# A change to a kernel

A Trainium2 kernel in raw Bass. Each change is traced through the code before it is run; then its result is given, and at the end why.

## The inputs

From the reference program:

~~~python
D_MODEL = 1024
BATCH = 1
SEQ = 1024
DEPTH = 1
DEC_BATCH = 8
DEC_SEQ = 1
PAST_LEN = 2048
PAGE_SIZE = 128
MLA_HEADS = 8
MLA_Q_RANK = 256
MLA_KV_RANK = 128
MLA_NOPE_DIM = 64
MLA_ROPE_DIM = 32
MLA_V_DIM = 64
MLA_LATENT = MLA_KV_RANK + MLA_ROPE_DIM
DIL_PATTERNS = ((128, 1), (512, 4), (2048, 16))
DIL_GROUP_HEADS = 4
DIL_HEADS = DIL_GROUP_HEADS * len(DIL_PATTERNS)
DIL_HEAD_DIM = 64
D_FF = 2816
ROPE_THETA = 10000.0
RMS_EPS = 1e-6
Q_BLOCK = 128
N_BRANCHES = 2
IN_SPLITS = (MLA_Q_RANK, MLA_KV_RANK, MLA_ROPE_DIM,
             DIL_HEADS * DIL_HEAD_DIM, DIL_HEADS * DIL_HEAD_DIM, DIL_HEADS * DIL_HEAD_DIM,
             N_BRANCHES * D_MODEL)
IN_COLS = sum(IN_SPLITS)
kernel_name = "mla_dilated_gated_macaron_step"
~~~

The reference program's inputs, by name, type and shape:

~~~text
x_prompt: float32 [1, 1024, 1024]
x_sample: float32 [8, 1, 1024]
cache_mla: float32 [1, 160, 128, 160]
cache_win0: float32 [1, 8, 128, 2, 4, 64]
cache_win1: float32 [1, 8, 512, 2, 4, 64]
cache_win2: float32 [1, 8, 2048, 2, 4, 64]
page_table: int32 [8, 16]
norm_ffn1: float32 [1, 1024]
ffn1_w_gate: float32 [1, 1024, 2816]
ffn1_w_up: float32 [1, 1024, 2816]
ffn1_w_down: float32 [1, 2816, 1024]
norm_mix: float32 [1, 1024]
w_in: float32 [1, 1024, 4768]
b_gate: float32 [1, 2048]
mla_q_norm: float32 [1, 256]
mla_kv_norm: float32 [1, 128]
mla_w_uq: float32 [1, 256, 768]
mla_w_uk: float32 [1, 128, 8, 64]
mla_w_uv: float32 [1, 128, 8, 64]
w_o_mla: float32 [1, 512, 1024]
w_o_dil: float32 [1, 256, 1024]
w_out: float32 [1, 1024, 1024]
norm_ffn2: float32 [1, 1024]
ffn2_w_gate: float32 [1, 1024, 2816]
ffn2_w_up: float32 [1, 1024, 2816]
ffn2_w_down: float32 [1, 2816, 1024]
norm_final: float32 [1024]
~~~

## The kernel

This version passes the check below. Parts that the changes do not touch are left out, as marked.

~~~python
from contextlib import ExitStack
import numpy as np
import concourse.bass as bass
from concourse import mybir
F32 = mybir.dt.float32
F32R = mybir.dt.float32r
BF16 = mybir.dt.bfloat16
U16 = mybir.dt.uint16
I32 = mybir.dt.int32
ALU = mybir.AluOpType
ACT = mybir.ActivationFunctionType
AX = mybir.AxisListType.X
P = 128
# ... lines 14 to 16 left out
NS = 8
TOK = SEQ + NS
PAST = 2048
# ... lines 20 to 28 left out
GH = 4
# ... lines 30 to 32 left out
MH = 8
NPG = PAST // P
LAT = 160
MSCALE = float(96 ** -0.5)
DSCALE = float(HD ** -0.5)
# ... lines 38 to 42 left out
U_MIX = U_GATE + 16
# ... lines 44 to 47 left out
RAW = 2
# ... lines 49 to 59 left out
NREC = 8
class Tally:
    def __init__(self, sem):
        self.sem, self.k = sem, 0
    def by(self, instruction):
        instruction.then_inc(self.sem, 1)
        self.k += 1
        return self.k
def build(nc, io):
    with ExitStack() as ctx:
        def sem(name):
            return ctx.enter_context(nc.semaphore(name))
        def sb(name, shape, dt=F32):
            return ctx.enter_context(nc.sbuf_tensor(name, shape, dt))
        rope_m = sb("rope_m", [P, TOK])
        gains = sb("gains", [P, N_GAIN])
        ident = sb("ident", [P, P])
# ... lines 77 to 83 stand in the diff
        bias_col = sb("bias_col", [P, 2])
        st_negm = sb("st_negm", [P, 8])
        st_max = sb("st_max", [P, 8])
        st_den = sb("st_den", [P, 8])
        st_rden = sb("st_rden", [P, 8])
        qs_all = sb("qs_all", [P, MH, NS])
        samp = sb("samp", [P, 4 * NG, NS])
        ckv_s = sb("ckv_s", [P, NS])
        kr_s = sb("kr_s", [32, NS])
        osd = sb("osd", [P, 2, NS])
        m32 = sb("m32", [P, 3, TW])
        base = (nc.sbuf_base + 31) // 32 * 32
        ARENA = 197856
        sb("arena", [P, (ARENA + 32) // 4])
        def at(offset, name, shape, dt=F32):
            n = 4
            for s in shape[1:]:
                n *= s
            assert offset % 32 == 0 and offset + n <= ARENA, (name, offset, n)
            return nc.alloc_sbuf_tensor_at(name, shape, dt, offset=base + offset)
# ... lines 104 to 140 left out
        v_pair = [at(24704, "v_pair0", [P, 8, P]), at(57472, "v_pair1", [P, 8, P])]
        probsT = [at(28800, "probsT0", [P, 2, 6, 256]), at(41088, "probsT1", [P, 2, 8, 256])]
        probs = [at(61568, "probs0", [P, 1024]), at(74304, "probs1", [P, 1024])]
# ... lines 144 to 169 stand in the diff
        u_d = at(73984, "u_d", [NS * GH, 3, NG * HD])
        n_d = at(76288, "n_d", [NS * GH, 16])
        qk_n = at(76352, "qk_n", [NS * GH, NG * HD])
# ... lines 173 to 194 left out
        ps = ctx.enter_context(nc.psum_tensor("ps", [P, 8, 512], F32))
# ... lines 196 to 262 left out
        dec_landed = sem("dec_landed")
        x_kept = sem("x_kept")
        x_back = sem("x_back")
# ... lines 266 to 279 stand in the diff
        dd_v = sem("dd_v")
        dd_act = sem("dd_act")
        dd_pool = sem("dd_pool")
# ... lines 283 to 320 left out
        def add_square(eng, V, q, t, m):
# ... lines 322 to 332 left out
            V.tensor_tensor(acc[:, tile(t)], other, sq[:, e % 4, 0:w], ALU.add).then_inc(acc_done, 1)
        def lower(eng, V, q, t, m):
            e = KD * t + m
            eng.wait_ge(u_hi_done, 24 * q + e + 1)
            V.tensor_tensor(u_lo[:, m, tile(t)], xn[:, e % 3, 0:TILES[t][1]], u_hi[:, m, tile(t)].bitcast(F32),
                            ALU.subtract).then_inc(u_ready, 1)
        def group_tile(g, n):
            s, per = STRIDE[g], SEQ // P // STRIDE[g]
            first = n // per + (n % per) * P * s
# ... lines 342 to 370 left out
        def filler(S):
            i, s = divmod(S, 16)
            j = None
            first = 4 if i == 0 else 0
            if i < 3 and first <= s < first + 10:
                j = 10 * (i + 1) + s - first
# ... lines 377 to 380 left out
                           4: (4 * i - 1, (6, 7))})
            k, kbs = pv.get(s, (None, ()))
            return j, k, kbs
# ... lines 384 to 389 stand in the diff
        V_SLOT = [U_V % RING, (U_V + 1) % RING, (U_V + 2) % RING, (U_V + 3) % RING]
        def by_sequence(z):
            return z.rearrange("p (b x) -> p b x", x=136)[:, :, 0:MH].rearrange("p b h -> p h b")
        DD_N, DD_T, DD_X, DD_P, DD_LAST = 8, 9, 10, 11, 12
        DD_PARTS = {DD_LAST: range(0, 3), DD_LAST + 2: range(3, 6), DD_LAST + 4: range(6, NS)}
# ... lines 395 to 399 left out
        def _(sp):
# ... lines 401 to 403 left out
            def shift_window(g, first, n):
# ... lines 405 to 443 left out
            for p in range(4):
# ... lines 445 to 449 left out
                with sp.Fori(0, NPG) as j:
                    for k in range(2):
                        page = sp.value_load(pages[0:1, bass.ds(2 * j + (2 * NPG * p + k), 1)], min_val=0,
# ... lines 453 to 470 left out
            sp.wait_ge(latn_read, NS)
            for b in range(NS):
                sp.dma_start(q_b[:, b], io["q_nat"][b:b + 1].to_broadcast([P, NG * 256])).then_inc(kvd_landed[b], 16)
# ... lines 474 to 524 left out
            first = U_MIX + RAW + KD
            with sp.Fori(0, N1) as i:
                for k in range(4):
                    sp.wait_ge(split_done, 4 * i + (first + k - RAW + 1))
# ... lines 529 to 533 left out
            with sp.Fori(0, n_loop) as i:
                for k in range(4):
                    sp.wait_ge(split_done, 4 * i + (first + k - RAW + 1))
# ... lines 537 to 548 left out
        def _(pool):
            def split_unit(n, s, landed, used, to=None):
# ... lines 551 to 554 left out
                nc.gpsimd.tensor_tensor(hi, raw[:, s % RAW], zero[:].to_broadcast([P, UW]),
                                        ALU.add).then_inc(w_hi_done, 1)
                pool.wait_ge(w_hi_done, n + 1)
                nc.gpsimd.tensor_tensor(lo, raw[:, s % RAW], hi.bitcast(F32), ALU.subtract).then_inc(split_done, 1)
            nc.gpsimd.memset(zero[:], 0.0).then_inc(cleared, 1)
# ... lines 560 to 593 left out
            assert U_GATE % RING == 0 and (U_V - 2) % RING == 0
            assert (U_PROJ + 2) % RING == 0 and U_MIX % RING == 0 and U_FFN2 % RING == 0
            for i in range(4):
# ... lines 597 to 599 left out
                nc.gpsimd.tensor_tensor(pw_hi[:], pw_raw[:], zero[:].to_broadcast([P, PW]),
                                        ALU.add).then_inc(pw_hi_done, 1)
                pool.wait_ge(pw_hi_done, i + 1)
                nc.gpsimd.tensor_tensor(pw_lo[:], pw_raw[:], pw_hi[:].bitcast(F32),
                                        ALU.subtract).then_inc(pw_split, 1)
            pool.wait_ge(pv_ready, 16)
# ... lines 606 to 616 stand in the diff
                if b >= 2:
                    pool.wait_ge(dd_v, b - 1)
                nc.gpsimd.tensor_tensor(qk_d[:, b % 2], kv_d[:, :, b, 0:256],
                                        q_b[:, b].rearrange("p (g c) -> p g c", g=NG), ALU.mult).then_inc(dd_pool, 1)
# ... lines 621 to 626 left out
        def _(pe):
            mm = nc.tensor.matmul
            def mm3(out, wh, wl, xh, xl, start, stop):
                a = mm(out, wh, xh, start=start, stop=False)
                mm(out, wh, xl, start=False, stop=False)
                return a, mm(out, wl, xh, start=False, stop=stop)
            def norm(q, t):
# ... lines 634 to 636 left out
                mm(ps[:, t, 0:TILES[t][1]], ones[:], acc[:, tile(t)], start=True, stop=True).then_inc(ss_ready, 1)
# ... lines 638 to 814 left out
            def scores(S):
# ... lines 816 to 823 left out
                for a in range(0, n + 1, 4):
                    w = min(4, n + 1 - a) * P
                    bank = 2 * (S % 2) + a // 4
# ... lines 827 to 880 left out
                    transposes(S - 1)
            values(14, (4, 5))
            transposes(N_MLA - 1)
# ... lines 884 to 901 stand in the diff
            pe.wait_ge(dec_landed, 32)
            pe.wait_ge(qs_kept, 10)
            for h in range(MH):
# ... lines 905 to 951 stand in the diff
                    pe.wait_ge(dd_v, N_DDS)
                    for g in range(NG):
                        last = nc.tensor.transpose(DD_S[g], s_d[:, g], ident[:])
                    dd.by(last)
                if s == DD_P:
                    pe.wait_ge(dd_v, N_DDP)
                    for g in range(NG):
                        last = nc.tensor.transpose(ps[:, 6, 256 + g * 32:256 + (g + 1) * 32], p_d[:, g],
                                                   ident[0:32, 0:32])
                    dd.by(last)
                if s in DD_PARTS:
                    pe.wait_ge(go_kept, s - 2)
                    pe.wait_ge(dd_v, N_DDP + 1)
                    first, end = GH * DD_PARTS[s][0], GH * (DD_PARTS[s][-1] + 1)
# ... lines 966 to 977 left out
            def gscores(s):
# ... lines 979 to 987 left out
                for j in (0, 2, 1, 3):
                    h = SLOT_HEAD[j]
                    rows = slice(64 * (h % 2), 64 * (h % 2) + 64)
# ... lines 991 to 993 left out
                for half in range(2):
                    out = ps[:, 2 * (s % 2) + half, :].rearrange("p (j c) -> p j c", j=2)[:, :, 0:w]
                    last = mm(out, identb[:], mask.unsqueeze(1).to_broadcast([P, 2, w]), start=False, stop=True,
                              skip_group_check=True)
# ... lines 998 to 1065 left out
            for m in range(KD):
# ... lines 1067 to 1069 left out
                for t in range(NT):
                    j = NT * m + t
                    bank = 2 * ((j + 2) % 3)
# ... lines 1073 to 1108 left out
        def _(act):
# ... lines 1110 to 1123 left out
            def upper(q, t, m):
                if q < 3:
                    e = KD * t + m
                    act.wait_ge(xn_done, 24 * q + e + 1)
                    A(u_hi[:, m, tile(t)], xn[:, e % 3, 0:TILES[t][1]], ACT.Copy).then_inc(u_hi_done, 1)
# ... lines 1129 to 1170 left out
            def hidden(f, c, par, p):
                for t in range(NT):
# ... lines 1173 to 1181 left out
                    A(h_hi[:, par, c, tile(t)], h32[:, b, 0:w], ACT.Copy).then_inc(h_hi_done, 1)
# ... lines 1183 to 1198 left out
            for t in range(NT):
                for c in range(2):
                    act.wait_ge(proj_ready, 2 * t + c + 1)
                    A(cq[:, c, tile(t)], ps[:, 3 * c + t, 0:TILES[t][1]], ACT.Copy).then_inc(act_read, 1)
            for c in range(2, N_CHUNK):
                if c == 3:
                    continue
                for t in range(NT):
                    w = TILES[t][1]
                    act.wait_ge(proj_ready, 3 * c + t + 1)
                    bank = 3 * (c % 2) + t
                    if c == 2:
                        A(ckv[:, tile(t)], ps[:, bank, 0:w], ACT.Copy).then_inc(act_read, 1)
# ... lines 1212 to 1243 left out
            for k in range(2):
                for t in range(NT):
# ... lines 1246 to 1249 left out
                    bank = t if k == 0 else (3, 0, 1)[t]
# ... lines 1251 to 1267 left out
            for k in range(2):
                A(cq_hi[:, k], cq[:, k], ACT.Copy).then_inc(c_hi_done, 1)
            A(ckv_hi[:], ckv[:], ACT.Copy).then_inc(c_hi_done, 1)
            act.wait_ge(c_ready, 2)
            def rope_rows(par, h, r):
                A(kT[par][h][r:r + 32], kr[64:96, 0:SEQ], ACT.Copy).then_inc(kT_rope, 1)
# ... lines 1274 to 1276 left out
            A(ckv_s[:], ckv[:, SEQ:TOK], ACT.Copy).then_inc(kT_rope, 1)
            A(kr_s[:], kr[64:96, SEQ:TOK], ACT.Copy).then_inc(kT_rope, 1)
            P0 = 3 * N_CHUNK
            A0 = n_act_read(15, 2)
            for i in range(4):
                for k in range(4):
# ... lines 1283 to 1287 left out
                    for t in range(NT):
                        w = TILES[t][1]
                        act.wait_ge(proj_ready, 12 * i + (P0 + 3 * k + t + 1))
                        A(stage[:, slot, tile(t)], ps[:, 3 * (k % 2) + t, 0:w], ACT.Sigmoid,
                          bias=bias_col[:, k % 2:k % 2 + 1]).then_inc(act_read, 1)
# ... lines 1293 to 1295 left out
            def projected(j):
# ... lines 1297 to 1299 left out
                bank = (7 if i > 0 else 6 + e if e < 2 else 6 if e == 8 else e - 2)
                act.wait_ge(pj_ready, j + 1)
                if e < 2:
                    A(kT[i % 2][0][0:64, 512 * e:512 * e + 512], ps[0:64, bank, :], ACT.Copy).then_inc(pj_act, 1)
                elif e < 8:
                    h, t = divmod(e - 2, NT)
                    A(qT[i % 2][h][0:64, tile(t)], ps[0:64, bank, 0:TILES[t][1]], ACT.Copy).then_inc(pj_act, 1)
# ... lines 1307 to 1309 left out
            def exponential(S):
# ... lines 1311 to 1315 left out
                A(probs[S % 2][:, 0:w], ps[:, 2 * (S % 2):2 * (S % 2) + 2, :].rearrange("p a c -> p (a c)")[:, 0:w],
                  ACT.Exp, bias=st_negm[:, S % 8:S % 8 + 1], scale=MSCALE,
                  accum_out=st_den[:, S % 8:S % 8 + 1]).then_inc(probs_done, 1)
            def copy_odd(S):
# ... lines 1320 to 1322 left out
                for gr in GROUP_OF[s]:
                    if gr % 2:
# ... lines 1325 to 1328 left out
                        A(probsT[k % 2][:, h, a:a + w, (n % 2) * P:(n % 2) * P + P],
                          ps[:, 5, 0:w * P].rearrange("p (k c) -> p k c", k=w), ACT.Copy).then_inc(pT_odd, 1)
# ... lines 1331 to 1359 left out
            act.wait_ge(pT_ready, 24 * 4)
            act.dma_start(wukT[:], io["wukT"]).then_inc(dec_landed, 16)
            act.dma_start(wuv[:], io["wuv"]).then_inc(dec_landed, 16)
# ... lines 1363 to 1388 stand in the diff
            def dsampled(s):
                if s == DD_X:
                    act.wait_ge(dd_v, N_DDX)
                    for g in range(NG):
                        dda.by(A(p_d[:, g], DD_S[g], ACT.Exp, bias=n_d[:, 5:6], scale=DSCALE,
                                 accum_out=n_d[:, 6 + g:7 + g]))
                    dda.by(A(n_d[:, 10:13], n_d[:, 0:3], ACT.Exp, bias=n_d[:, 5:6], scale=DSCALE,
                             accum_out=n_d[:, 9:10]))
            def gcopy_odd(s):
# ... lines 1398 to 1400 left out
                A(gprobsT[:, s % 2, 512:1024].rearrange("p (j c) -> p j c", j=2)[:, :, 0:w],
                  ps[:, 5, :].rearrange("p (j c) -> p j c", j=2)[:, :, 0:w], ACT.Copy).then_inc(gT_odd, 1)
            act.wait_ge(om_done, OM_ALL)
            for s in range(24):
# ... lines 1405 to 1408 left out
                for j in range(GH):
                    last = A(gprobs[:, s % 2, 256 * j:256 * j + w],
                             ps[:, 2 * (s % 2) + j // 2, 256 * (j % 2):256 * (j % 2) + w], ACT.Exp,
                             bias=rec[:, s % NREC, 256 + j:257 + j], scale=DSCALE,
                             accum_out=rec[:, s % NREC, 260 + j:261 + j])
# ... lines 1414 to 1418 left out
            A(wgt[:], wgt[:], ACT.Exp).then_inc(cb_act, 1)
            for k in range(4):
                half, c = divmod(k, 2)
                act.wait_ge(oa_ready, k + 1)
                A(od_hi[:, c, half * 512:half * 512 + 512], ps[:, 2 * c + half, :], ACT.Copy).then_inc(od_hi_done, 1)
            A(od_hi[:, :, SEQ:TOK], osd[:], ACT.Copy).then_inc(od_hi_done, 1)
            for j in range(NT * KD):
                m, t = divmod(j, NT)
                act.wait_ge(merged, j + 1)
                A(m_hi[:, m, tile(t)], m32[:, j % 3, 0:TILES[t][1]], ACT.Copy).then_inc(m_hi_done, 1)
# ... lines 1429 to 1432 left out
        def _(dve):
            V = nc.vector
            def reciprocal(q, t):
                dve.wait_ge(std_done, 3 * q + t + 1)
                V.reciprocal(rstd[:, tile(t)], rstd[:, tile(t)]).then_inc(r_done, 1)
            def normalize(q, t, m):
# ... lines 1439 to 1446 left out
                V.scalar_tensor_tensor(dst, x[:, m, tile(t)], gains[:, G_NORM[q] + m:G_NORM[q] + m + 1],
                                       rstd[:, tile(t)], ALU.mult, ALU.mult).then_inc(xn_done, 1)
# ... lines 1449 to 1475 left out
            def hidden(f, c, par, between=None):
                for t in range(NT):
# ... lines 1478 to 1483 left out
                    V.tensor_tensor(h32[:, b, 0:w], ps[:, 3 + t, 0:w], silu[:, b, 0:w], ALU.mult).then_inc(h_mul, 1)
# ... lines 1485 to 1487 left out
                    V.tensor_tensor(h_lo[:, par, c, tile(t)], h32[:, b, 0:w], h_hi[:, par, c, tile(t)].bitcast(F32),
                                    ALU.subtract).then_inc(h_ready, 1)
            def add_down_block(p, j, m, t):
                dve.wait_ge(down_ready, 24 * p + (j + 2))
                V.scalar_tensor_tensor(x[:, m, tile(t)], ps[:, 6 + j % 2, 0:TILES[t][1]], 0.5, x[:, m, tile(t)],
                                       ALU.mult, ALU.add).then_inc(down_evac, 1)
# ... lines 1494 to 1511 left out
            for c in range(3, N_CHUNK):
                for t in range(NT):
                    w = TILES[t][1]
                    bank = 3 * (c % 2) + t
# ... lines 1516 to 1577 left out
            for k in range(3):
                dve.wait_ge(c_hi_done, k + 1)
                src, hi, lo = ((cq[:, k], cq_hi[:, k], cq_lo[:, k]) if k < 2 else (ckv[:], ckv_hi[:], ckv_lo[:]))
                V.tensor_tensor(lo, src, hi.bitcast(F32), ALU.subtract).then_inc(c_ready, 1)
            def projected(j):
# ... lines 1583 to 1585 left out
                bank = (7 if i > 0 else 6 + e if e < 2 else 7 if e == 9 else e - 2)
                dve.wait_ge(pj_ready, j + 1)
                if e < 2:
                    V.tensor_copy(kT[i % 2][1][0:64, 512 * e:512 * e + 512], ps[64:128, bank, :]).then_inc(pj_dve, 1)
                elif e < 8:
                    h, t = divmod(e - 2, NT)
                    V.tensor_tensor(qT[i % 2][h][64:128, tile(t)], ps[64:128, bank, 0:TILES[t][1]],
                                    rope_m[64:128, tile(t)], ALU.mult).then_inc(pj_dve, 1)
                    if t == NT - 1:
                        dve.wait_ge(pj_act, pj_act_count(j))
                        dve.wait_ge(pj_dve, pj_dve_count(j))
                        V.tensor_copy(qs_all[:, 2 * i + h], qT[i % 2][h][:, SEQ:TOK]).then_inc(qs_kept, 1)
# ... lines 1598 to 1600 left out
            def row_max(S):
# ... lines 1602 to 1604 left out
                V.tensor_reduce(st_max[:, S % 8:S % 8 + 1],
                                ps[:, 2 * (S % 2):2 * (S % 2) + 2, :].rearrange("p a c -> p (a c)")[:, 0:w],
                                axis=AX, op=ALU.max).then_inc(max_done, 1)
# ... lines 1608 to 1610 left out
            def scale(S):
# ... lines 1612 to 1614 left out
                V.reciprocal(st_rden[:, S % 8:S % 8 + 1], st_den[:, S % 8:S % 8 + 1]).then_inc(rden_done, 1)
# ... lines 1616 to 1630 left out
            def om_lower(k):
# ... lines 1632 to 1634 left out
                V.tensor_tensor(om_lo[:, i, cols], ps[:, OM_BANK[k], 0:256],
                                om_hi[:, i, cols].bitcast(F32), ALU.subtract).then_inc(om_done, 1)
# ... lines 1637 to 1640 left out
            for S in range(N_MLA):
                if S < N_MLA - 1:
                    row_max(S + 1)
                scale(S)
# ... lines 1645 to 1648 left out
                    projected(j)
                if pv_ends(S) is not None:
                    om_lower(pv_ends(S))
            om_lower(14)
# ... lines 1653 to 1709 stand in the diff
            d = Tally(dd_v)
            def dsampled(s):
                if s < NS:
                    dve.wait_ge(dd_pool, s + 1)
                    d.by(V.tensor_reduce(s_d[:, :, s * GH:(s + 1) * GH],
                                         qk_d[:, s % 2].rearrange("p g (h e) -> p g h e", h=GH), axis=AX, op=ALU.add))
                if s == DD_N:
                    dve.wait_ge(qd_landed, 16 * 3)
                    n = d.by(V.tensor_tensor(qk_n[:], u_d[:, 0], u_d[:, 1], ALU.mult))
                    dve.wait_ge(dd_v, n)
                    d.by(V.tensor_reduce(n_d[:, 0:3], qk_n[:].rearrange("p (g e) -> p g e", g=NG), axis=AX,
                                         op=ALU.add))
                    assert d.k == N_DDS
# ... lines 1723 to 1754 left out
            def gmax(s):
# ... lines 1756 to 1760 left out
                V.tensor_reduce(st_max[:, 4 * (s % 2):4 * (s % 2) + 4],
                                ps[:, 2 * (s % 2):2 * (s % 2) + 2, :].rearrange("p a (j c) -> p (a j) c", j=2)[:, :, 0:w],
                                axis=AX, op=ALU.max).then_inc(gmax_done, 1)
# ... lines 1764 to 1841 left out
            def mlower(j):
                m, t = divmod(j, NT)
                dve.wait_ge(m_hi_done, j + 1)
                V.tensor_tensor(m_lo[:, m, tile(t)], m32[:, j % 3, 0:TILES[t][1]], m_hi[:, m, tile(t)].bitcast(F32),
                                ALU.subtract).then_inc(m_ready, 1)
            for j in range(NT * KD):
                m, t = divmod(j, NT)
                w = TILES[t][1]
                bank = 2 * ((j + 2) % 3)
# ... lines 1851 to 1864 left out
                V.tensor_tensor(m32[:, j % 3, 0:w], y_mla, gated[:, 0:w], ALU.add).then_inc(merged, 1)
# ... lines 1866 to 1938 left out
def bf16_bits(a):
    return (a.astype(np.float32).view(np.uint32) >> 16).astype(np.uint16)
def tables():
    pos = np.concatenate([np.arange(SEQ), np.full(NS, PAST)]).astype(np.float32)
    def angles(dim):
        half = dim // 2
        inv = np.power(np.float32(10000.0), -np.arange(half, dtype=np.float32) * np.float32(2.0) / np.float32(dim))
        a = (pos[None, :] * inv[:, None].astype(np.float32)).astype(np.float32)
        return np.cos(a), np.sin(a)
    c, s = angles(HD)
    rope_c = np.concatenate([c, c, c, c])
    rope_s = np.concatenate([-s, s, -s, s])
    c, s = angles(32)
    rope_m = np.concatenate([c, c, -s, s] * 2)
# ... lines 1953 to 1959 stand in the diff
            "ident": np.eye(P, dtype=f), "ones": np.ones((P, P), f),
            "identb": bf16_bits(np.eye(P))}
SCRATCH = {
    "q_T": (NG, 2, P, SEQ), "gates": (16, P, TOK), "x_mid": (P, KD * TOK), "rec": (NG, SEQ, 264), "q_nat": (NS, NG * 256),
# ... lines 1964 to 1969 left out
def kernel(**inputs):
    import concourse.bacc as bacc
    from concourse.bass_utils import run_bass_kernel_spmd
    w = {k: np.asarray(v) for k, v in inputs.items()}
# ... lines 1974 to 2002 left out
    rows = np.concatenate([out["ckv_T"], out["kr_T"]]).T
# ... lines 2004 to 2014 left out
~~~

## The check

Each version is built for the chip and then run in the instruction-level simulator with its race detector on. The run must end, and the outputs must be finite and agree with the reference within bounds. A version can fail by a data race, a semaphore race, a deadlock, NaN or inf, wrong values, a read of memory that it has not written, or a refusal by the build. The simulator fills memory that was never written with NaN and refuses most reads of bytes that still belong to an earlier tile.

## Change 1, to the kernel above

~~~diff
--- before.py
+++ after.py
@@ -77,7 +77,7 @@
         ones = sb("ones", [P, P])
         identb = sb("identb", [P, P], BF16)
         masks = sb("masks", [P, 3 * P], BF16)
-        seq_mask = sb("seq_mask", [NS * MH, NS])
+        seq_mask = sb("seq_mask", [P, 2, NS])
         eps = sb("eps", [P, 1])
         zero = sb("zero", [P, 1])
         pages = sb("pages", [1, NS * NPG], I32)
@@ -144,26 +144,22 @@
         om_hi = at(82560, "om_hi", [P, 4, TOK], F32R)
         om_lo = at(99072, "om_lo", [P, 4, TOK], F32R)
         latn = at(115616, "latn", [P, NS * NPG, LAT])
-        lt_hi = at(24576, "lt_hi", [P, 4, 512], F32R)
-        lt_lo = at(32768, "lt_lo", [P, 4, 512], F32R)
-        krm = at(40960, "krm", [96, 4, 512], F32R)
-        kr_nat = at(49152, "kr_nat", [P, 2, NPG, 96])
-        z_hi = at(61440, "z_hi", [P, NS * 136], F32R)
-        z_lo = at(65792, "z_lo", [P, NS * 136], F32R)
-        z_rope = at(70144, "z_rope", [96, NS * 136], F32R)
+        lt = at(24576, "lt", [P, 8, 512])
+        krT = at(40960, "krT", [P, 8, P])
+        dprobs = at(45056, "dprobs", [P, 2, PAST])
+        kr_nat = at(45056, "kr_nat", [P, NS, NPG * 32])
+        dprobsT = at(24576, "dprobsT", [P, 2, NPG, P])
+        qabs = at(61440, "qabs", [P, NS, 32])
+        q_rope = at(62464, "q_rope", [P, NS, 32])
+        olat_n = at(63488, "olat_n", [P, 2, P])
+        olat = at(64512, "olat", [P, NS, 32])
+        s_new = at(65536, "s_new", [P, 2, NS])
+        s_newT = at(65600, "s_newT", [NS, 2, P])
+        ckv_nat = at(66624, "ckv_nat", [NS, P])
+        s_tmp = at(67136, "s_tmp", [P, 2, NS])
+        s_stat = at(67200, "s_stat", [P, 2, 8])
         wukT = at(74496, "wukT", [64, MH * P])
         wuv = at(78592, "wuv", [P, MH * 64])
-        qabs = at(80640, "qabs", [P, NS, MH])
-        q_rope = at(80896, "q_rope", [32, NS, MH])
-        s_tmp = at(81152, "s_tmp", [NS * MH, NS])
-        s_stat = at(81184, "s_stat", [NS * MH, 8])
-        s_new = at(81216, "s_new", [NS * MH, NS])
-        s_newT = at(81248, "s_newT", [NS, NS * MH])
-        ckv_nat = at(81504, "ckv_nat", [NS, P])
-        olat = at(82016, "olat", [P, NS, MH])
-        dprobs = at(24576, "dprobs", [NS * MH, PAST])
-        dprobsT = at(32768, "dprobsT", [P, NPG, NS * MH])
-        olatT = at(36864, "olatT", [MH, NS * P])
         kv_d = at(115616, "kv_d", [P, NG, NS, 512])
         q_b = at(164768, "q_b", [P, NS, NG * 256])
         qk_d = at(189344, "qk_d", [P, 2, NG, 256])
@@ -266,14 +262,17 @@
         latn_landed = [sem(f"latn_landed{s}") for s in range(NS // 2)]
         kr_packed = sem("kr_packed")
         lt_ready = sem("lt_ready")
-        lt_hi_done = sem("lt_hi_done")
-        lt_lo_done = sem("lt_lo_done")
-        lat_read = sem("lat_read")
+        lt_act = sem("lt_act")
+        lt_dve = sem("lt_dve")
         latn_read = sem("latn_read")
         q_zeroed = sem("q_zeroed")
+        dsc_ready = sem("dsc_ready")
+        dT_ready = sem("dT_ready")
+        dT_act = sem("dT_act")
+        dT_dve = sem("dT_dve")
         dm_pe = sem("dm_pe")
+        dm_act = sem("dm_act")
         dm_v = sem("dm_v")
-        dm_act = sem("dm_act")
         kvd_landed = [sem(f"kvd_landed{b}") for b in range(NS)]
         qd_landed = sem("qd_landed")
         dd_pe = sem("dd_pe")
@@ -384,6 +383,9 @@
         def pv_ends(S):
             _, k, kbs = filler(S)
             return k if k is not None and kbs[-1] == 2 * (k % 4) + 1 else None
+        DM_QABS, DM_SN, DM_NEG, DM_S_NEW, DM_RDEN, DM_NEW_T, DM_SCALED, DM_OLAT = 1, 3, (6, 12), (7, 15), (9, 17), (14, 18), 20, 21
+        DMP_QABS, DMP_SN, DMP_NEW_T, DMP_OLAT_T, DMP_OS = 1, 2, (3, 4), 5, 6
+        DMA_ROPE, DMA_EXP, DMA_OS = 4, (6, 8), (9, 10)
         def latent_slot(b):
             return (b + NS // 2) % NS
         GSTEPS = [(g, n) for g in range(NG) for n in range(8)]
@@ -606,11 +608,9 @@
             for b in range(NS):
                 if b % 2 == 0:
                     pool.wait_ge(latn_landed[b // 2], 16 * 2 * NPG)
-                if b >= 2:
-                    pool.wait_ge(lt_ready, 4 * (b - 1))
-                nc.gpsimd.tensor_tensor(kr_nat[:, b % 2].rearrange("p n (c f) -> p n c f", c=3),
-                                        latn[:, latent_slot(b) * NPG:(latent_slot(b) + 1) * NPG, P:LAT].unsqueeze(2).to_broadcast([P, NPG, 3, 32]),
-                                        zero[:].unsqueeze(2).unsqueeze(3).to_broadcast([P, NPG, 3, 32]), ALU.add
+                nc.gpsimd.tensor_tensor(kr_nat[:, b].rearrange("p (n f) -> p n f", f=32),
+                                        latn[:, latent_slot(b) * NPG:(latent_slot(b) + 1) * NPG, P:LAT],
+                                        zero[:].unsqueeze(2).to_broadcast([P, NPG, 32]), ALU.add
                                         ).then_inc(kr_packed, 1)
             for b in range(NS):
                 pool.wait_ge(kvd_landed[b], 64)
@@ -884,18 +884,79 @@
             values(15, range(8))
             dm = Tally(dm_pe)
             def latents_T(u):
-                b, k = divmod(u, 4)
-                if k == 0 and b % 2 == 0:
+                quad, q = divmod(u, 4)
+                r, k = divmod(quad, 4)
+                b = 4 * r + q
+                if k == 0 and q % 2 == 0:
                     pe.wait_ge(latn_landed[b // 2], 16 * 2 * NPG)
                 if k == 0:
                     pe.wait_ge(kr_packed, b + 1)
                 if u >= 2:
-                    pe.wait_ge(lt_lo_done, 2 * (u - 1))
+                    pe.wait_ge(lt_act, u - 1)
+                    pe.wait_ge(lt_dve, u - 1)
+                first = latent_slot(b) * NPG + 4 * k
                 for j in range(4):
-                    page = 4 * k + j
-                    nc.tensor.transpose(ps[:, 4 + u % 2, j * P:(j + 1) * P], latn[:, latent_slot(b) * NPG + page, 0:P], ident[:])
-                    last = nc.tensor.transpose(ps[0:96, 6 + u % 2, j * P:(j + 1) * P], kr_nat[:, b % 2, page], ident[:])
-                last.then_inc(lt_ready, 1)
+                    nc.tensor.transpose(ps[:, 4 + u % 2, j * P:(j + 1) * P], latn[:, first + j, 0:P], ident[:])
+                nc.tensor.transpose(ps[:, 6 + u % 2, 0:P], kr_nat[:, b, k * P:(k + 1) * P], ident[:]
+                                    ).then_inc(lt_ready, 1)
+            def decode_scores(quad):
+                r, k = divmod(quad, 4)
+                pe.wait_ge(lt_act, 4 * quad + 4)
+                pe.wait_ge(lt_dve, 4 * quad + 4)
+                if quad == 0:
+                    pe.wait_ge(dm_v, DM_QABS)
+                    pe.wait_ge(dm_act, DMA_ROPE)
+                if quad == 1:
+                    pe.wait_ge(dm_v, DM_SN)
+                if quad == 4:
+                    pe.wait_ge(dm_act, DMA_EXP[0])
+                for q in range(4):
+                    mm(ps[32 * q:32 * q + 32, k, :], qabs[:, 4 * r + q], lt[:, (4 * quad + q) % 8],
+                       start=True, stop=False, skip_group_check=True)
+                for i in range(4):
+                    for q in range(4):
+                        last = mm(ps[32 * q:32 * q + 32, k, i * P:(i + 1) * P], q_rope[32 * i:32 * i + 32, 4 * r + q],
+                                  krT[32 * i:32 * i + 32, (4 * quad + q) % 8], start=False, stop=i == 3,
+                                  skip_group_check=True)
+                last.then_inc(dsc_ready, 1)
+            def decode_PT(r):
+                if r == 0:
+                    pe.wait_ge(lt_act, 32)
+                    pe.wait_ge(lt_dve, 32)
+                pe.wait_ge(dm_act, DMA_EXP[r])
+                for g in range(4):
+                    e = 4 * r + g
+                    if e >= 2:
+                        pe.wait_ge(dT_act if e % 2 else dT_dve, (e - 2) // 2 + 1)
+                    for j in range(4):
+                        last = nc.tensor.transpose(ps[:, 4 + e % 2, j * P:(j + 1) * P],
+                                                   dprobs[:, r, (4 * g + j) * P:(4 * g + j + 1) * P], ident[:])
+                    last.then_inc(dT_ready, 1)
+                pe.wait_ge(dm_v, DM_S_NEW[r])
+                if r == 1:
+                    pe.wait_ge(dm_v, DM_NEW_T[0])
+                last = nc.tensor.transpose(ps[0:NS, 7, r * P:(r + 1) * P], s_new[:, r], ident[:])
+                if r == 0:
+                    last = nc.tensor.transpose(ps[0:NS, 7, 2 * P:3 * P], ckv_s[:], ident[:])
+                dm.by(last)
+            def decode_values(r):
+                pe.wait_ge(dm_v, DM_NEW_T[r])
+                pe.wait_ge(dT_act, 2 * r + 2)
+                pe.wait_ge(dT_dve, 2 * r + 2)
+                if r == 1:
+                    pe.wait_ge(dm_act, DMA_EXP[1])
+                bank = (6, 0)[r]
+                for j in range(-1, NPG):
+                    for q in range(4):
+                        rows = slice(32 * q, 32 * q + 32)
+                        if j < 0:
+                            last = mm(ps[rows, bank, 0:P], s_newT[:, r, rows], ckv_nat[:], start=True, stop=False,
+                                      skip_group_check=True)
+                        else:
+                            last = mm(ps[rows, bank, 0:P], dprobsT[:, r, j, rows],
+                                      latn[:, latent_slot(4 * r + q) * NPG + j, 0:P], start=False, stop=j == NPG - 1,
+                                      skip_group_check=True)
+                last.then_inc(latn_read, NS // 2)
             pe.wait_ge(om_done, OM_MLA)
             latents_T(0)
             latents_T(1)
@@ -905,47 +966,35 @@
                 last = mm(ps[:, 0, h * NS:(h + 1) * NS], wukT[:, h * P:(h + 1) * P], qs_all[0:64, h],
                           start=True, stop=True)
             dm.by(last)
-            pe.wait_ge(dm_v, 4)
-            pe.wait_ge(dm_act, 4)
-            for u in range(4 * NS):
-                b, k = divmod(u, 4)
-                if u + 2 < 4 * NS:
-                    latents_T(u + 2)
-                pe.wait_ge(lt_lo_done, 2 * u + 2)
-                z = slice(b * P, (b + 1) * P)
-                out = ps[:, k, :]
-                mm(out, z_hi[:, z], lt_hi[:, u % 4], start=b == 0, stop=False)
-                mm(out, z_lo[:, z], lt_hi[:, u % 4], start=False, stop=False)
-                mm(out, z_hi[:, z], lt_lo[:, u % 4], start=False, stop=False)
-                mm(out, z_rope[:, z], krm[:, u % 4], start=False, stop=b == NS - 1).then_inc(lat_read, 1)
-            mm(ps[0:64, 4, 0:NS], qabs[:].rearrange("p b h -> p (b h)"), ckv_s[:], start=True, stop=False)
-            dm.by(mm(ps[0:64, 4, 0:NS], q_rope[:].rearrange("p b h -> p (b h)"), kr_s[:], start=False, stop=True))
-            pe.wait_ge(dm_v, 13)
-            for j in range(NPG):
-                last = nc.tensor.transpose(ps[:, 5 + j // 8, (j % 8) * 64:(j % 8 + 1) * 64],
-                                           dprobs[:, j * P:(j + 1) * P], ident[0:64, 0:64])
+            for u in range(2, 8):
+                latents_T(u)
+            pe.wait_ge(dm_v, DM_QABS)
+            pe.wait_ge(dm_act, DMA_ROPE)
+            for r in range(2):
+                mm(ps[:, 1, r * NS:(r + 1) * NS], qabs[:, 4 * r:4 * r + 4].rearrange("p b h -> p (b h)"), ckv_s[:],
+                   start=True, stop=False)
+                last = mm(ps[:, 1, r * NS:(r + 1) * NS],
+                          q_rope[0:32, 4 * r:4 * r + 4].rearrange("p b h -> p (b h)"), kr_s[:], start=False, stop=True)
             dm.by(last)
-            nc.tensor.transpose(ps[0:NS, 7, 0:64], s_new[:], ident[0:64, 0:64])
-            dm.by(nc.tensor.transpose(ps[0:NS, 7, 64:64 + P], ckv_s[:], ident[:]))
-            pe.wait_ge(dm_v, 15)
-            pe.wait_ge(dm_act, 8)
-            for b in range(NS):
-                out = ps[0:MH, b // 4, (b % 4) * P:(b % 4 + 1) * P]
-                heads = slice(b * MH, (b + 1) * MH)
-                mm(out, s_newT[:, heads], ckv_nat[:], start=True, stop=False)
-                for j in range(NPG):
-                    last = mm(out, dprobsT[:, j, heads], latn[:, latent_slot(b) * NPG + j, 0:P], start=False, stop=j == NPG - 1)
-                last.then_inc(latn_read, 1)
-            pe.wait_ge(dm_v, 16)
-            for b in range(NS):
-                last = nc.tensor.transpose(ps[:, 2, b * MH:(b + 1) * MH], olatT[:, b * P:(b + 1) * P],
-                                           ident[0:MH, 0:MH])
+            for quad in range(8):
+                decode_scores(quad)
+                if quad < 6:
+                    for q in range(4):
+                        latents_T(4 * (quad + 2) + q)
+            decode_PT(0)
+            decode_values(0)
+            decode_PT(1)
+            decode_values(1)
+            pe.wait_ge(dm_v, DM_SCALED)
+            for r in range(2):
+                last = nc.tensor.transpose(ps[:, 1, r * P:(r + 1) * P], olat_n[:, r], ident[:])
             dm.by(last)
-            pe.wait_ge(dm_v, 17)
+            pe.wait_ge(dm_v, DM_OLAT)
             for h in range(MH):
                 last = mm(ps[(h % 2) * 64:(h % 2) * 64 + 64, 3 + h % 2, (h // 2) * NS:(h // 2 + 1) * NS],
                           wuv[:, h * 64:(h + 1) * 64], olat[:, :, h], start=True, stop=True)
             dm.by(last)
+            assert dm.k == DMP_OS
             dd = Tally(dd_pe)
             def dsampled(s):
                 if s == DD_T:
@@ -1363,26 +1412,40 @@
             keep_om(15)
             da = Tally(dm_act)
             act.wait_ge(om_done, OM_MLA)
-            A(z_rope[:], zero[0:96].to_broadcast([96, NS * 136]), ACT.Copy).then_inc(q_zeroed, 1)
             act.wait_ge(qs_kept, 10)
-            act.wait_ge(q_zeroed, 3)
-            for k in range(3):
-                da.by(A(by_sequence(z_rope[32 * k:32 * k + 32]), qs_all[64:96], ACT.Copy))
-            da.by(A(q_rope[:].rearrange("p b h -> p h b"), qs_all[64:96], ACT.Copy))
-            for u in range(4 * NS):
+            act.wait_ge(q_zeroed, 2)
+            for i in range(4):
+                da.by(A(q_rope[32 * i:32 * i + 32, :, 0:MH].rearrange("p b h -> p h b"), qs_all[64:96], ACT.Copy))
+            def latents_copy(u):
                 act.wait_ge(lt_ready, u + 1)
-                if u >= 4:
-                    act.wait_ge(lat_read, u - 3)
-                A(lt_hi[:, u % 4], ps[:, 4 + u % 2, :], ACT.Copy).then_inc(lt_hi_done, 1)
-                A(krm[:, u % 4], ps[0:96, 6 + u % 2, :], ACT.Copy).then_inc(lt_hi_done, 1)
-            act.wait_ge(dm_v, 9)
-            da.by(A(dprobs[:], ps[0:64, 0:4, :].rearrange("p a c -> p (a c)"), ACT.Exp,
-                    bias=s_stat[:, 3:4], scale=MSCALE, accum_out=s_stat[:, 4:5]))
-            da.by(A(s_stat[:, 5:6], s_stat[:, 0:1], ACT.Exp, bias=s_stat[:, 3:4], scale=MSCALE))
-            act.wait_ge(dm_pe, 3)
-            for k in range(2):
-                da.by(A(dprobsT[:, 8 * k:8 * k + 8], ps[:, 5 + k, :], ACT.Copy))
-            act.wait_ge(dm_pe, 6)
+                if u >= 8:
+                    act.wait_ge(dsc_ready, u // 4 - 1)
+                if u % 2:
+                    A(lt[:, u % 8], ps[:, 4 + u % 2, :], ACT.Copy).then_inc(lt_act, 1)
+                else:
+                    A(krT[:, u % 8], ps[:, 6 + u % 2, 0:P], ACT.Copy).then_inc(lt_act, 1)
+            def decode_exp(r):
+                act.wait_ge(dm_v, DM_NEG[r])
+                da.by(A(dprobs[:, r], ps[:, 0:4, :].rearrange("p a c -> p (a c)"), ACT.Exp,
+                        bias=s_stat[:, r, 3:4], scale=MSCALE, accum_out=s_stat[:, r, 4:5]))
+                n = da.by(A(s_stat[:, r, 5:6], s_stat[:, r, 0:1], ACT.Exp, bias=s_stat[:, r, 3:4], scale=MSCALE))
+                assert n == DMA_EXP[r]
+            def probs_copy(e):
+                r, g = divmod(e, 4)
+                act.wait_ge(dT_ready, e + 1)
+                A(dprobsT[:, r, 4 * g:4 * g + 4], ps[:, 4 + e % 2, :].rearrange("p (j c) -> p j c", j=4), ACT.Copy
+                  ).then_inc(dT_act, 1)
+            for u in range(20):
+                latents_copy(u)
+            decode_exp(0)
+            for u in range(20, 32):
+                latents_copy(u)
+            probs_copy(1)
+            probs_copy(3)
+            decode_exp(1)
+            probs_copy(5)
+            probs_copy(7)
+            act.wait_ge(dm_pe, DMP_OS)
             da.by(A(om_hi[0:64, :, SEQ:TOK], ps[0:64, 3, 0:32].rearrange("p (k b) -> p k b", k=4), ACT.Copy))
             da.by(A(om_hi[64:128, :, SEQ:TOK], ps[64:128, 4, 0:32].rearrange("p (k b) -> p k b", k=4), ACT.Copy))
             dda = Tally(dd_act)
@@ -1653,57 +1716,88 @@
             copy_even(N_MLA - 1)
             om_lower(15)
             dv = Tally(dm_v)
-            for z in (z_hi, z_lo):
-                V.tensor_tensor(z[:], zero[:].to_broadcast([P, NS * 136]), zero[:].to_broadcast([P, NS * 136]),
-                                ALU.add).then_inc(q_zeroed, 1)
+            for z in (qabs, q_rope):
+                V.tensor_tensor(z[:].rearrange("p b h -> p (b h)"), zero[:].to_broadcast([P, NS * 32]),
+                                zero[:].to_broadcast([P, NS * 32]), ALU.add).then_inc(q_zeroed, 1)
             V.tensor_copy(samp[64:96, 0:MH], qs_all[96:128]).then_inc(qs_kept, 1)
             dve.wait_ge(qs_kept, 9)
             V.tensor_tensor(qs_all[64:96], qs_all[64:96], samp[64:96, 0:MH], ALU.add).then_inc(qs_kept, 1)
-            dve.wait_ge(dm_pe, 1)
-            dve.wait_ge(q_zeroed, 3)
-            q = ps[:, 0, 0:64].rearrange("p (h b) -> p h b", h=MH)
-            n = dv.by(V.tensor_copy(by_sequence(z_hi[:]), q))
-            dv.by(V.tensor_copy(qabs[:].rearrange("p b h -> p h b"), q))
+            def latents_copy(u):
+                dve.wait_ge(lt_ready, u + 1)
+                if u >= 8:
+                    dve.wait_ge(dsc_ready, u // 4 - 1)
+                if u % 2:
+                    V.tensor_copy(krT[:, u % 8], ps[:, 6 + u % 2, 0:P]).then_inc(lt_dve, 1)
+                else:
+                    V.tensor_copy(lt[:, u % 8], ps[:, 4 + u % 2, :]).then_inc(lt_dve, 1)
+            def decode_max(r):
+                dve.wait_ge(dsc_ready, 4 * r + 4)
+                n = dv.by(V.tensor_reduce(s_stat[:, r, 1:2], ps[:, 0:4, :].rearrange("p a c -> p (a c)"), axis=AX,
+                                          op=ALU.max))
+                dve.wait_ge(dm_v, n)
+                n = dv.by(V.tensor_tensor(s_stat[:, r, 2:3], s_stat[:, r, 0:1], s_stat[:, r, 1:2], ALU.max))
+                dve.wait_ge(dm_v, n)
+                n = dv.by(V.tensor_scalar(s_stat[:, r, 3:4], s_stat[:, r, 2:3], -MSCALE, None, ALU.mult))
+                assert n == DM_NEG[r], n
+            def decode_den(r):
+                dve.wait_ge(dm_act, DMA_EXP[r])
+                n = dv.by(V.tensor_scalar(s_new[:, r], seq_mask[:, r], s_stat[:, r, 5:6], None, ALU.mult))
+                assert n == DM_S_NEW[r], n
+                n = dv.by(V.tensor_tensor(s_stat[:, r, 6:7], s_stat[:, r, 4:5], s_stat[:, r, 5:6], ALU.add))
+                dve.wait_ge(dm_v, n)
+                dv.by(V.reciprocal(s_stat[:, r, 7:8], s_stat[:, r, 6:7]))
+            def probs_copy(e):
+                r, g = divmod(e, 4)
+                dve.wait_ge(dT_ready, e + 1)
+                V.tensor_copy(dprobsT[:, r, 4 * g:4 * g + 4], ps[:, 4 + e % 2, :].rearrange("p (j c) -> p j c", j=4)
+                              ).then_inc(dT_dve, 1)
+            def new_kept(r):
+                dve.wait_ge(dm_pe, DMP_NEW_T[r])
+                n = dv.by(V.tensor_copy(s_newT[:, r], ps[0:NS, 7, r * P:(r + 1) * P]))
+                if r == 0:
+                    n = dv.by(V.tensor_copy(ckv_nat[:], ps[0:NS, 7, 2 * P:3 * P]))
+                assert n == DM_NEW_T[r], n
+            def olat_scale(r):
+                dve.wait_ge(latn_read, NS // 2 * (r + 1))
+                dve.wait_ge(dm_v, DM_RDEN[r])
+                dv.by(V.tensor_scalar(olat_n[:, r], ps[:, (6, 0)[r], 0:P], s_stat[:, r, 7:8], None, ALU.mult))
+            latents_copy(0)
+            latents_copy(1)
+            dve.wait_ge(dm_pe, DMP_QABS)
+            dve.wait_ge(q_zeroed, 2)
+            dv.by(V.tensor_copy(qabs[:, :, 0:MH].rearrange("p b h -> p h b"),
+                                ps[:, 0, 0:64].rearrange("p (h b) -> p h b", h=MH)))
+            for u in range(2, 8):
+                latents_copy(u)
+            dve.wait_ge(dm_pe, DMP_SN)
+            n = dv.by(V.tensor_tensor(s_tmp[:], ps[:, 1, 0:2 * NS].rearrange("p (r b) -> p r b", r=2), seq_mask[:],
+                                      ALU.mult))
             dve.wait_ge(dm_v, n)
-            dv.by(V.tensor_tensor(by_sequence(z_lo[:]), q, by_sequence(z_hi[:]).bitcast(F32), ALU.subtract))
-            dve.wait_ge(dm_act, 3)
-            zr = by_sequence(z_rope[64:96])
-            dv.by(V.tensor_tensor(zr, qs_all[64:96], zr.bitcast(F32), ALU.subtract))
-            for u in range(4 * NS):
-                dve.wait_ge(lt_hi_done, 2 * u + 2)
-                if u >= 4:
-                    dve.wait_ge(lat_read, u - 3)
-                V.tensor_tensor(lt_lo[:, u % 4], ps[:, 4 + u % 2, :], lt_hi[:, u % 4].bitcast(F32), ALU.subtract
-                                ).then_inc(lt_lo_done, 1)
-                V.tensor_tensor(krm[32:64, u % 4], ps[32:64, 6 + u % 2, :], krm[32:64, u % 4].bitcast(F32),
-                                ALU.subtract).then_inc(lt_lo_done, 1)
-            dve.wait_ge(dm_pe, 2)
-            dv.by(V.tensor_tensor(s_tmp[:], ps[0:64, 4, 0:NS], seq_mask[:], ALU.mult))
-            dve.wait_ge(dm_v, 5)
-            dv.by(V.tensor_reduce(s_stat[:, 0:1], s_tmp[:], axis=AX, op=ALU.add))
-            dve.wait_ge(lat_read, 4 * NS)
-            dv.by(V.tensor_reduce(s_stat[:, 1:2], ps[0:64, 0:4, :].rearrange("p a c -> p (a c)"), axis=AX,
-                                  op=ALU.max))
-            dve.wait_ge(dm_v, 7)
-            dv.by(V.tensor_tensor(s_stat[:, 2:3], s_stat[:, 0:1], s_stat[:, 1:2], ALU.max))
-            dve.wait_ge(dm_v, 8)
-            dv.by(V.tensor_scalar(s_stat[:, 3:4], s_stat[:, 2:3], -MSCALE, None, ALU.mult))
-            dve.wait_ge(dm_act, 6)
-            dv.by(V.tensor_tensor(s_stat[:, 6:7], s_stat[:, 4:5], s_stat[:, 5:6], ALU.add))
-            dve.wait_ge(dm_v, 10)
-            dv.by(V.reciprocal(s_stat[:, 7:8], s_stat[:, 6:7]))
-            dve.wait_ge(dm_v, 11)
-            dv.by(V.tensor_scalar(s_new[:], seq_mask[:], s_stat[:, 5:6], s_stat[:, 7:8], ALU.mult, ALU.mult))
-            dv.by(V.tensor_scalar(dprobs[:], dprobs[:], s_stat[:, 7:8], None, ALU.mult))
-            dve.wait_ge(dm_pe, 4)
-            dv.by(V.tensor_copy(s_newT[:], ps[0:NS, 7, 0:64]))
-            dv.by(V.tensor_copy(ckv_nat[:], ps[0:NS, 7, 64:64 + P]))
-            dve.wait_ge(latn_read, NS)
-            dv.by(V.tensor_copy(olatT[:], ps[0:MH, 0:2, :].rearrange("p a c -> p (a c)")))
-            dve.wait_ge(dm_pe, 5)
-            dv.by(V.tensor_copy(olat[:].rearrange("p b h -> p (b h)"), ps[:, 2, 0:64]))
+            n = dv.by(V.tensor_reduce(s_stat[:, :, 0], s_tmp[:], axis=AX, op=ALU.add))
+            assert n == DM_SN
+            dve.wait_ge(dm_v, n)
+            for u in range(8, 20):
+                latents_copy(u)
+            decode_max(0)
+            for u in range(20, 32):
+                latents_copy(u)
+                if u == 23:
+                    decode_den(0)
+            probs_copy(0)
+            decode_max(1)
+            probs_copy(2)
+            new_kept(0)
+            decode_den(1)
+            probs_copy(4)
+            probs_copy(6)
+            new_kept(1)
+            olat_scale(0)
+            olat_scale(1)
+            dve.wait_ge(dm_pe, DMP_OLAT_T)
+            n = dv.by(V.tensor_copy(olat[:].rearrange("p b h -> p (b h)"), ps[:, 1, 0:2 * P]))
+            assert n == DM_OLAT, n
             for k in range(2):
-                dve.wait_ge(dm_act, 9 + k)
+                dve.wait_ge(dm_act, DMA_OS[k])
                 r = slice(64 * k, 64 * k + 64)
                 V.tensor_tensor(om_lo[r, :, SEQ:TOK], ps[r, 3 + k, 0:32].rearrange("p (k b) -> p k b", k=4),
                                 om_hi[r, :, SEQ:TOK].bitcast(F32), ALU.subtract).then_inc(om_done, 1)
@@ -1953,7 +2047,8 @@
     i, j = np.arange(P)[:, None], np.arange(P)[None, :]
     seen = np.concatenate([j >= i, j <= i, (j <= i) & ((i - j) % 2 == 0)], axis=1)
     masks = np.where(seen, 0.0, -1e30)
-    seq_mask = (np.arange(NS * MH)[:, None] // MH == np.arange(NS)[None, :])
+    row, group = np.arange(P)[:, None, None], np.arange(2)[None, :, None]
+    seq_mask = (4 * group + row // 32 == np.arange(NS)[None, None, :]) & (row % 32 < MH)
     f = np.float32
     return {"rope_c": rope_c.astype(f), "rope_s": rope_s.astype(f), "rope_m": rope_m.astype(f),
             "masks": bf16_bits(masks), "seq_mask": seq_mask.astype(f),
~~~

### Trace

1. Hunks in order.
- `seq_mask` becomes [P,2,NS], and its table row changes.
- Arena: `lt`, `krT`, `dprobs`, `kr_nat`, `dprobsT`, `qabs`, `q_rope`, `olat_n` and small tiles replace the z/lt_hi/lt_lo set.
- Semaphores: `lt_act`, `lt_dve`, `dsc_ready`, `dT_*` are added; `lat_read`, `lt_hi_done`, `lt_lo_done` go. The DM constants are new.
- Pool packs `kr_nat` per sequence, without the `lt_ready` wait.
- PE: `latents_T`, `decode_scores`, `decode_PT`, `decode_values`; banks 0-3 hold scores, 4-7 staging, 6/0 outputs, 1 and 7 small items.
- ACT and DVE: copies split by parity, softmax per group r, scaling after the values.

2. Arena bytes. `lt` 24576+16384=40960; `krT` +4096=45056; `dprobs` and `kr_nat` both 45056..61440; `dprobsT` 24576..40960 lies on `lt`; `qabs` to 62464, `q_rope` to 63488, `olat_n` to 64512, `olat` to 65536, `s_new` to 65600, `s_newT` to 66624, `ckv_nat` to 67136, `s_tmp` to 67200, `s_stat` to 67264. `wukT` starts at 74496. The intended overlaps are exactly two. `seq_mask` grows from 32 to 64 bytes; the total cannot be formed.

3. Does `dprobs` overwrite `kr_nat` still to be read? `dprobs[:,0]` covers `kr_nat` b=0..3, which u=0..15 read. `decode_exp(0)` waits `dm_v` 6, after `decode_max(0)` waits `dsc_ready` 4. Quad 3 follows u=15 on PE, and the Trainium skill's TensorE page says matmuls complete in program order. `dprobs[:,1]` needs `dsc_ready` 8, after u=31. Both halves are ordered.

4. Does Pool write `kr_nat` too early? It now begins at 45056, over `probsT1` (41088..57472) and `v_pair1` (57472..61568). `pool.wait_ge(pv_ready, 16)` stands before the loop, after all 16 value units by its count; the increment line is left out. The dropped `lt_ready` wait guarded a two-slot ring; there are now eight slots. `kr_packed` b+1 is awaited at k==0 for each b.

5. Ring of eight, by hand. Copy u=8 (slot 0) waits `dsc_ready` 1, quad 0 having read slots 0..3. Copy 16 waits 3, and slot 0 was read by quad 2. Copy 31 waits 6, and slot 7 was read by quad 5. Staging: `latents_T(u)` waits `lt_act` and `lt_dve` u-1, so u-2 is copied. For even u, DVE reads bank 4 and ACT bank 6; for odd u, ACT reads 5 and DVE 7. The engines never share a bank.

6. Tallies. `dm_v`: qabs 1; tmp 2, sn 3; max0 4-6; den0 7-9; max1 10-12; kept0 13,14; den1 15-17; kept1 18; scale 19,20; olat 21. All constants match. `dm_act`: 4 rope, 5-6, 7-8, 9-10. `dm_pe`: 1,2,3,4,5,6. `q_zeroed` gets two increments for waits of 2.

7. Deadlock around the first softmax? PE issues u=0,1, qabs, u=2..7, then SN. DVE copies 0,1, takes qabs, copies 2..7, waits `dm_pe` 2: satisfied. After quad 3, `latents_T(20)` and `(21)` need copies through 19. DVE finishes 19, sees `dsc_ready` 4, reaches 6; ACT's exp reaches 6 and copies 20. DVE copies 20..23 and then den(0), whose exp is already done. Quad 4 waits copy 19 and `DMA_EXP[0]`; it rewrites bank 0, whose max and exp reads precede that count. Quad 7 needs copy 31, which needs only `dsc_ready` 6.

8. Deadlock in the second part? `decode_PT(0)`: e=2 waits `dT_dve` 1, e=3 waits `dT_act` 1. DVE does copy 0, max(1), copy 2; ACT does 1, 3, then exp(1) on `dm_v` 12. `new_kept(0)` waits `dm_pe` 3, which PE gives after `dm_v` 7. `decode_values(0)` needs 14 and two copies each. `decode_PT(1)` waits exp 8; e=6 waits `dT_dve` 3, copy 4, after den(1), whose exp is done. `decode_values(1)` needs 18. `olat_scale` follows `latn_read` 4 and 8. The chain moves.

9. `dprobsT` on `lt`: chunk e lies on slot e. Even slots are DVE's in both roles, odd ones ACT's, and `dT_ready` follows quad 7. Bank 4 or 5 is rewritten at e only after copy e-2. Bank 7 cols P:2P are rewritten after `DM_NEW_T[0]`. Bank 6 was last read by copy 30 (`lt_act` 32). Bank 0 waits exp(1). Bank 1 is rewritten after `DM_SCALED`. Banks 3 and 4 for wuv: exp(1) and `dT_dve` 4 precede.

10. Accumulation bits. In `decode_scores`, each q starts with `start=True` over 512 columns of quadrant q; the skill's PSUM page says the clear covers bank × written quadrants, so other q survive. The rope products then add. In SN, r=1's start clears bits in bank 1, but r=0 is finished and data stays. `decode_values` starts each quadrant once.

11. Row tiles: `q_rope[32 * i:...]` places K=32 products on four row groups, all writing bank k, and i=0,q=0 and i=1,q=0 share a quadrant. Could those collide? The skill's PSUM page says TensorE writes from different row tiles into one bank × quadrant can collide on silicon. Nothing separates them but queue order, with three other matmuls between. The check is the simulator; one queue in program order gives correct sums there, and whether its bank check covers this pair no printed line shows. This suspicion stays partly open.

12. Values. `kr_nat` columns k·128+32i+f are page 4k+i, so `krT[32i+f]` matches `q_rope` block i and output columns i·128. The latn transposes put page 4k+j at column j·128. Rows 8..31 of each block have zero queries: score 0, exponent 1, denominator 2049, finite. The mask picks b=4r+q for h<8. `s_newT` [8,128] against `ckv_nat` [8,128] adds the new token; reciprocal scaling after the sum is equivalent. Transposed `olat_n` columns r·128+32q+h equal 32b+h of `olat`.

13. First writes and legality. `qabs` and `q_rope` are zeroed, then `q_zeroed` 2 is awaited before the partial writes; PE waits `DM_QABS` and `DMA_ROPE`. Their bytes lay on `probs0`/`v_pair1`, read before `om_lower(15)`. `s_stat` column 0 is written by the reduce and awaited at 3. Each same-engine dependent pair in the softmax statistics has a `dm_v` wait. Start partitions are 0/32/64/96, and each DVE op has one PSUM input.

14. `latn_read` now goes 0,4,8. Any threshold up to 4 passes with b 0..3 finished, and higher ones with all finished, so later DMA over `latn` is never early. Occupants of 63488..67264 loaded on `latn_read` would sit in left-out lines; this is not guessed.

15. Forecast: every counted chain closes. The riskiest new access is `dprobs` over `kr_nat`, closed by `dve.wait_ge(dsc_ready, 4 * r + 4)`. The residual risk is the row-tile sharing of step 11 and unseen aliases. A pass is expected.

Verdict before the run: it passes the check (chance of passing: 73 in 100).

### Result

The version failed with a data race.

~~~text
PsumBankConflict: PSUM bank conflict (core 0): PE WRITE(ps) and the earlier PE WRITE(ps) both use PSUM bank 0, partitions 0-31, and nothing orders them: the earlier instruction is PE instruction #8444 and engine PE is only synchronized with PE instructions through #8425. PSUM collision: two Tensor Engine matmuls from different row tiles (stationary operands at SBUF partitions 0 and 32, tiling mode 32x32) write the same PSUM bank quadrant (partitions 0-31 and 0-31) without ordering. The PE array runs different row tiles of one tiling mode concurrently; on trn2 this is NRT error 1004 (PSUM_COLLISION) at 4 or more fp32 columns per matmul and silently wrong sums at 1-2 columns.
Prior Instruction I-10944 :  PE Matmult out=[dt.float32@ps_set:[[4096, 32], [1, 128]]] in=[dt.float32@krT_101_set:[[1024, 32], [1, 128]], dt.float32@q_rope_106_set:[[256, 32], [1, 32]]] start_tensor_calc=False stop_tensor_calc=False tile_size=(32, 32) tile_position=(0, 0) 
Current Instruction I-10948 :  PE Matmult out=[dt.float32@ps_set+128:[[4096, 32], [1, 128]]] in=[dt.float32@krT_101_set+32768:[[1024, 32], [1, 128]], dt.float32@q_rope_106_set+8192:[[256, 32], [1, 32]]] start_tensor_calc=False stop_tensor_calc=False tile_size=(32, 32) tile_position=(32, 0) 
~~~

## Trying a fix

Step 11 of the trace found this pair and left it open. I-10944 is the `q_rope` product with i=0, q=0 in bank 0, I-10948 the one with i=1: stationary partitions 0 and 32, both on output partitions 0-31. PE is synchronized only through #8425, before #8444. This repair supplies a completion wait between successive `i`.

~~~diff
--- before.py
+++ after.py
@@ -268,4 +268,5 @@
         q_zeroed = sem("q_zeroed")
         dsc_ready = sem("dsc_ready")
+        rope_tile = sem("rope_tile")
         dT_ready = sem("dT_ready")
         dT_act = sem("dT_act")
@@ -919,4 +920,7 @@
                                   krT[32 * i:32 * i + 32, (4 * quad + q) % 8], start=False, stop=i == 3,
                                   skip_group_check=True)
+                    if i < 3:
+                        last.then_inc(rope_tile, 1)
+                        pe.wait_ge(rope_tile, 3 * quad + i + 1)
                 last.then_inc(dsc_ready, 1)
             def decode_PT(r):
~~~

Each row tile's four products complete before the next row tile writes the same bank and quadrants. The counts are 1 to 24, three per quad, each raised by an instruction already issued, so no wait can block. Quad 4 returns to bank 0 only after `DMA_EXP[0]`, which follows `dsc_ready` 4. `decode_values` keeps one row tile in its small products. The new risks are one more semaphore and a later fault, in values or in left-out aliases, that this one hid. Chance of passing: 80 in 100.

The patched version passed the check.

The run confirms that waiting between row tiles removes the reported conflict, and that no second fault shows in the check; the patched version was not run on a chip. The patch cures the fault: PE waits for completed products before the next `i` writes bank `k`. It gives up any overlap between the row tiles of one quad. The packed operands of the change stay.

## Why change 1 failed

The rule is in the message and on the PSUM page of the Trainium skill: different row tiles of one tiling mode must not write one bank × quadrant unordered, and queue order does not order them. Before the change the decode score products into banks 0-3, K=128 or K=96, all started at partition 0, so no two of them came from different row tiles.

A chip would be harmed: at 128 columns per matmul the skill page gives error 1004 (not run here).

The trace in hindsight. Step 11 went wrong in its weighing. It found the pair and cited the right rule, then leaned on "one queue in program order gives correct sums there" and left the suspicion "partly open".

Printed facts made a failure the better forecast, although no line printed before the run showed that the detector covers this pair. The check includes a race detector, and nothing but queue order separates `i` from `i + 1`. The in-order completion that step 3 uses for `kr_nat` orders a later reuse behind a semaphore; it does not keep two such writes apart.

Step 15 then reduced this to "residual risk" and named `dprobs` over `kr_nat` as the riskiest access. The patched version supplies the missing wait on completion.

To carry over. When a change slices matmul operands at different start partitions, such as 32i with K=32 or 64i with K=64, list for each bank and 32-partition quadrant which row tiles write it. Two different row tiles of one tiling mode with only queue order between them can collide in PSUM, even when their columns are disjoint.
